# A change to a kernel

A Trainium2 kernel in Tile. Each change is traced through the code before it is run; then its result is given, and at the end why.

## The inputs

From the reference program:

~~~python
D_MODEL = 2048
BATCH = 1
SEQ = 512
DEPTH = 1
HEAD_DIM = 64
A_Q_HEADS = 12
A_KV_HEADS = 4
A_GROUP = A_Q_HEADS // A_KV_HEADS
WINDOW = 128
BLOCK = 128
B_HEADS = 12
C_HEADS = 4
C_HEAD_DIM = 128
MEM_TOKENS = 256
N_BRANCHES = 3
A_WIDTH = A_Q_HEADS * HEAD_DIM
A_KV_WIDTH = A_KV_HEADS * HEAD_DIM
B_WIDTH = B_HEADS * HEAD_DIM
C_WIDTH = C_HEADS * C_HEAD_DIM
EPS = 1e-6
NEG = -1e30
IN_SIZES = (A_WIDTH, A_KV_WIDTH, A_KV_WIDTH, A_WIDTH,
            B_WIDTH, B_WIDTH, B_WIDTH, B_WIDTH, B_HEADS,
            C_WIDTH, C_WIDTH,
            N_BRANCHES * D_MODEL)
IN_WIDTH = sum(IN_SIZES)
IN_OFFSETS = tuple(int(o) for o in np.cumsum(IN_SIZES)[:-1])
kernel_name = "hybrid_swa_fox_memory_gated_block"
_drawn_inputs = setup_inputs
def setup_inputs(seed: int = 0) -> dict:
    key = jax.random.key(seed)
    ks = jax.random.split(key, 20)
    f32 = jnp.float32
    nrm = lambda k, shape: jax.random.normal(k, shape, f32)
    return {
        "x": nrm(ks[0], (BATCH, SEQ, D_MODEL)),
        "mem": nrm(ks[1], (BATCH, MEM_TOKENS, D_MODEL)),
        "norm_gain": 1.0 + 0.02 * nrm(ks[2], (DEPTH, D_MODEL)),
        "mem_norm_gain": 1.0 + 0.02 * nrm(ks[3], (DEPTH, D_MODEL)),
        "w_in": nrm(ks[4], (DEPTH, D_MODEL, IN_WIDTH)) * D_MODEL ** -0.5,
        "b_forget": 3.0 + 0.5 * nrm(ks[5], (DEPTH, B_HEADS)),
        "q_gain_a": 1.0 + 0.02 * nrm(ks[6], (DEPTH, HEAD_DIM)),
        "k_gain_a": 1.0 + 0.02 * nrm(ks[7], (DEPTH, HEAD_DIM)),
        "sinks_a": 0.5 * nrm(ks[8], (DEPTH, A_Q_HEADS)),
        "q_gain_b": 1.0 + 0.02 * nrm(ks[9], (DEPTH, HEAD_DIM)),
        "k_gain_b": 1.0 + 0.02 * nrm(ks[10], (DEPTH, HEAD_DIM)),
        "q_gain_c": 1.0 + 0.02 * nrm(ks[11], (DEPTH, C_HEAD_DIM)),
        "k_gain_c": 1.0 + 0.02 * nrm(ks[12], (DEPTH, C_HEAD_DIM)),
        "w_mem_kv": nrm(ks[13], (DEPTH, D_MODEL, 2 * C_WIDTH)) * D_MODEL ** -0.5,
        "w_branch_a": nrm(ks[14], (DEPTH, A_WIDTH, D_MODEL)) * A_WIDTH ** -0.5,
        "w_branch_b": nrm(ks[15], (DEPTH, B_WIDTH, D_MODEL)) * B_WIDTH ** -0.5,
        "w_branch_c": nrm(ks[16], (DEPTH, C_WIDTH, D_MODEL)) * C_WIDTH ** -0.5,
        "w_out": nrm(ks[17], (DEPTH, D_MODEL, D_MODEL)) * D_MODEL ** -0.5,
    }
def setup_inputs(seed=0):
    import zlib
    import numpy as np
    out = dict(_drawn_inputs(seed))
    spreads = {}
    factors = {'norm_gain': 8.0,
     'mem_norm_gain': 8.0,
     'b_forget': 2.972,
     'q_gain_a': 8.0,
     'k_gain_a': 8.0,
     'sinks_a': 200.0,
     'q_gain_b': 8.0,
     'k_gain_b': 8.0,
     'q_gain_c': 8.0,
     'k_gain_c': 8.0}
    for name, (base, spread) in spreads.items():
        noise = np.random.default_rng([zlib.crc32(name.encode()), seed]).standard_normal(out[name].shape)
        drawn = base * np.exp(spread * noise) if base else spread * noise
        out[name] = __import__('jax').numpy.asarray(drawn.astype(out[name].dtype))
    for name, factor in factors.items():
        out[name] = (out[name] * factor).astype(out[name].dtype)
    return out
~~~

## The kernel

This version passes the check below. Parts that the changes do not touch are left out, as marked.

~~~python
import heapq
import itertools
from contextlib import ExitStack
import numpy as np
import concourse.bass as bass
import concourse.tile as tile
from concourse import mybir
from concourse._compat import with_exitstack
from concourse.masks import make_identity
F32 = mybir.dt.float32
F32R = mybir.dt.float32r
AF = mybir.ActivationFunctionType
ALU = mybir.AluOpType
AX = mybir.AxisListType
PSUM = bass.MemoryType.PSUM
P = 128
D = 2048
S = 512
M = 256
KT = D // P
NT = S // P
# ... lines 22 to 25 left out
QC, ZC, GATE = 5132, 5644, 6156
UK = 2
# ... lines 28 to 30 left out
BASES_C = (10, 18, 26, 34)
STEPS_B = (-11, -8, -4, -2, 0, 1, 1.5, 2.5, 3, 5, 12, 12.5, 14, 15.5)
STEPS_A = (-6, -5, 0, -1.5, 6.5, 8, 11)
STEPS_C = (-7, -5, 0.5, 1, 6.5, 8, 11)
@with_exitstack
def tile_hybrid_block(ctx, tc, xT, x, memT, mem, ng, mng, w_in, b_forget, gqa, gka, sinks, gqb, gkb, gqc, gkc,
                      w_mem, w_a, w_b, w_c, w_out, relm, out):
    nc = tc.nc
    ve, ac, po, pe, sy = nc.vector, nc.scalar, nc.gpsimd, nc.tensor, nc.sync
# ... lines 40 to 46 stand in the diff
    ident = cp.tile([P, P], F32, name="ident")
# ... lines 48 to 58 stand in the diff
    mngt = cp.tile([P, KT], F32, name="mngt")
    ac.dma_start(out=ngt, in_=ng)
    gains = {}
    mhalf = cp.tile([P, 8], F32, name="mhalf")
    po.memset(mhalf, -0.5)
    ac.activation(relt[:, :8], mhalf, AF.Exp)
    def late_constants():
        sy.dma_start(out=mngt, in_=mng)
        sy.dma_start(out=bfor, in_=b_forget.partition_broadcast(P))
        sy.dma_start(out=nsink, in_=sinks.partition_broadcast(P))
        later(20, lambda: po.tensor_scalar(nsink, nsink, -1.0, None, op0=ALU.mult))
        sy.dma_start(out=relt, in_=relm)
# ... lines 71 to 83 left out
    rstd, rstd2, mrstd = rstds[:, 0:NT], rstds[:, NT:2 * NT], rstds[:, 2 * NT:2 * NT + 2]
    cq = cp.tile([P, NT, 12], F32, name="cq")
    cdram = nc.dram_tensor("c_rows", (12, S), F32, kind="Internal").ap()
    ysd = {n: nc.dram_tensor(f"ys_{n}", (k * P, S), F32, kind="Internal").ap() for n, k in (("A", 6), ("B", 6), ("C", 4))}
    gdr = [nc.dram_tensor(f"gates_{i}", (S, D), F32, kind="Internal").ap() for i in range(3)]
# ... lines 89 to 91 left out
    clock = [0.0]
    def at_slot(t, f):
        heapq.heappush(agenda, (t, next(seq), f))
    def later(dt, f):
        at_slot(clock[0] + dt, f)
# ... lines 97 to 102 left out
    def flush():
        assert not chains
        while agenda:
            heapq.heappop(agenda)[2]()
    chains, chain_end = [], [0.0]
# ... lines 108 to 129 left out
    def w_tile(which, dtype=F32R):
# ... lines 131 to 133 left out
        raw = w_tile("a", F32)
# ... lines 135 to 145 left out
        res = []
# ... lines 147 to 149 left out
            def low(i=i, hi=hi, lo=lo):
                ve.tensor_sub(lo[:, :n], raw[:, i, :n], f32(hi[:, :n]))
# ... lines 152 to 158 left out
        return ps.tile([P, 512], F32, tag="pj", bufs=4, name=name)
# ... lines 160 to 165 left out
        def add(self, name, segs, kind, act, nkt, evac, pre=None):
            banks = {}
            nu = nkt if kind == "mem" else nkt // UK
            for u in range(nu):
                self.units.append((name, segs, kind, act, evac, pre, u, nu, banks))
# ... lines 171 to 234 left out
    st = Stream()
    def act_x(u):
        return ah[u], al[u]
    tok = tc.tile_pool(name="tok", bufs=1)
    tokp = tok.__enter__()
    early = tc.tile_pool(name="early", bufs=1)
# ... lines 241 to 249 left out
        raw, h, l = w_tile("a", F32), w_tile("b"), w_tile("c")
        t = earlyp.tile([P, UK, S], F32, tag="xraw", bufs=3, name="xraw0")
        res = []
# ... lines 253 to 268 left out
        sy.dma_start(out=t, in_=xT[u * UK * P:(u + 1) * UK * P, :].rearrange("(k p) n -> p k n", p=P))
# ... lines 270 to 297 left out
        ss = earlyp.tile([P, 2, 2], F32, name="ss_m")
# ... lines 299 to 302 left out
        def finish():
            v = earlyp.tile([P, 2], F32, name="v_m")
            ve.tensor_tensor(v, ss[:, :, 0], ss[:, :, 1], op=ALU.add)
            ve.tensor_scalar(v, v, 1.0 / D, EPS, op0=ALU.mult, op1=ALU.add)
            power(mrstd, v, 2)
# ... lines 308 to 311 left out
        return tokp.tile([P, NT, n], F32, tag=tag, bufs=bufs, name=name)
    def normalise(t, nh, hd, name, wait, bare=None):
        n = nh * hd
        r = cp.tile([P, 3, 8], F32, tag="nr", bufs=4, name=f"nr_{name}")
        ss, v, rs = (r[:, i, :nh] for i in range(3))
# ... lines 317 to 329 left out
        later(wait, square)
        later(wait + 3, scale)
    toks = {}
    klt, kcnt = [], [0]
    def evac_qk(key, tag, n, hd, bufs, scale=rstd, nt=NT, after=None, wait=0.5):
        nh = n // hd
        state = {}
        def f(b, pb, c0=0):
            if after is not None:
                after(b, pb)
            if b == 0:
                state["t"] = tokp.tile([P, nt, n], F32, tag=tag, bufs=bufs, name=f"t_{key}")
            t = state["t"]
            if scale is None:
                ac.copy(t[:, b, :], pb[:, c0:c0 + n])
            else:
                ac.activation(t[:, b, :], pb[:, c0:c0 + n], AF.Copy, scale=scale[:, b:b + 1])
            normalise(t[:, b, :], nh, hd, f"{key}{b}", wait, b if scale is None else None)
            if b == nt - 1:
                toks[key] = t
        return f
    def evac_v(key, nh):
        state = {}
        def f(b, pb, c0=0):
            if b == 0:
                state["v"] = tokp.tile([P, NT, nh, P], F32R, tag="V", bufs=1, name=f"V_{key}")
            v = state["v"]
            n = nh * 64
            src = pb[:, c0:c0 + n].rearrange("p (h d) -> p h d", d=64)
            ac.activation(v[:, b, :, 0:64], src, AF.Copy, scale=rstd[:, b:b + 1])
            ve.scalar_tensor_tensor(out=v[:, b, :, 64:128], in0=src, scalar=rstd[:, b:b + 1],
                                    in1=f32(v[:, b, :, 0:64]), op0=ALU.mult, op1=ALU.subtract)
            if b == NT - 1:
                toks[key] = v
# ... lines 364 to 366 left out
        ve.scalar_tensor_tensor(out=fl[:, b, :], in0=pb[:, 384:396], scalar=rstd[:, b:b + 1], in1=bfor,
                                op0=ALU.mult, op1=ALU.add)
# ... lines 369 to 398 left out
        rows = earlyp.tile([12, S], F32, name="f_rows")
# ... lines 400 to 403 left out
        ve.tensor_tensor_scan(cr, rows, zero, 0.0, op0=ALU.add, op1=ALU.add)
        sy.dma_start(out=cdram, in_=cr)
# ... lines 406 to 415 left out
    at = Attn()
    def tbank(name):
        return ps.tile([P, 512], F32, tag="T", bufs=2, name=name)
    def sbank(name):
        return ps.tile([P, 512], F32, tag="S", bufs=2, name=name)
    def avbank(name):
        return ps.tile([P, 512], F32, tag="T", bufs=2, name=name)
# ... lines 423 to 427 left out
    def q_stack(tb, half, g, name, n=S):
        q = at.p.tile([P, S], F32R, tag="Q", bufs=3, name=name)
# ... lines 430 to 435 left out
        kh = at.p.tile([P, S], F32R, tag="KH", bufs=3, name=name)
# ... lines 437 to 446 left out
        def low():
            ve.tensor_tensor(dst_lo, src, f32(dst_hi), op=ALU.subtract)
            release("T")
        later(0.5, low)
    def pv_out(av, dst, half, name):
        def copy():
            tmp = tokp.tile([P, 512], F32, tag="sc", bufs=2, name=name)
            ac.copy(tmp[0:64, :], av[64:128, :])
            later(1, lambda: add(tmp))
        def add(tmp):
            ve.tensor_tensor(dst, av[0:64, :], tmp[0:64, :], op=ALU.add)
            release("T")
# ... lines 459 to 496 left out
                s["hi"] = at.p.tile([P, 1280], F32R, tag="PH", bufs=1, name=f"phB{h}")
                s["lo"] = at.p.tile([P, 1280], F32R, tag="PL", bufs=1, name=f"plB{h}")
# ... lines 499 to 526 left out
    def head_A(h, kv):
# ... lines 528 to 531 left out
                bi = s["bi"] = at.p.tile([P, S], F32, tag="bias", bufs=2, name=f"biA{h}")
                po.tensor_scalar(bi[:, :256], relt, -float(slopes[h]), None, op0=ALU.mult)
                p = at.p.tile([P, 1280], F32, tag="P", bufs=2, name=f"pA{h}")
# ... lines 535 to 550 left out
        def s2(g):
            pv = s["p"]
            if g == 0:
                s["hi"] = at.p.tile([P, 1280], F32R, tag="PH", bufs=1, name=f"phA{h}")
                s["lo"] = at.p.tile([P, 1280], F32R, tag="PL", bufs=1, name=f"plA{h}")
# ... lines 556 to 565 left out
        def s3():
            q, kh, kl, v, hv = kv()
            av = avbank(f"avA{h}")
# ... lines 569 to 574 left out
        def done():
# ... lines 576 to 579 left out
    def head_C(h, kv):
        s = {}
        def s1(pr):
            qh, ql, kh, kl, vh, vl = kv()
            if pr == 0:
                p = at.p.tile([P, 1280], F32, tag="P", bufs=2, name=f"pC{h}")
# ... lines 586 to 597 left out
            for i in (2 * pr, 2 * pr + 1):
                later(0.5, lambda i=i: ac.activation(pv[:, i, :], sb[:, i % 2, :], AF.Exp, bias=nm[:, i % 2:i % 2 + 1],
                                                     scale=1.0, accum_out=den[:, i:i + 1]))
                later(2, lambda i=i: scaled(pv[:, i, :], den, i))
        def s2(j):
            pv = s["p"]
            if j == 0:
                s["hi"] = at.p.tile([P, 1280], F32R, tag="PH", bufs=1, name=f"phC{h}")
                s["lo"] = at.p.tile([P, 1280], F32R, tag="PL", bufs=1, name=f"plC{h}")
# ... lines 607 to 609 left out
            split(s["hi"][:, j * S:(j + 1) * S], s["lo"][:, j * S:(j + 1) * S], tb)
        def s3():
            qh, ql, kh, kl, vh, vl = kv()
            av = avbank(f"avC{h}")
            c = slice(h * P, (h + 1) * P)
            n = 0
            for j in range(2):
                ph, pl = s["hi"][:, j * S:(j + 1) * S], s["lo"][:, j * S:(j + 1) * S]
                for a, m in ((vh[:, j, c], ph), (vh[:, j, c], pl), (vl[:, j, c], ph)):
# ... lines 619 to 631 stand in the diff
        o = STEPS_C
        return [(o[2], ["P"], lambda: s1(0)), (o[3], [], lambda: (s1(1), done())), (o[4], ["T", "PT"], lambda: s2(0)),
                (o[5], ["T"], lambda: (s2(1), release("P"))), (o[6], ["T"], lambda: (s3(), release("PT")))]
    def plan(bases, heads):
        t0 = clock[0]
        for base, steps in zip(bases, heads, strict=True):
            Chain(t0 + base, steps)
    def heads_B(part):
        cache = {}
        def prep(pr, which):
            if which == "q":
                cb = at.p.tile([P, 2, S], F32, tag="cb", bufs=2, name=f"cb{part}{pr}")
# ... lines 644 to 647 left out
            src = toks[f"{which}B{part}"]
# ... lines 649 to 652 left out
        def mk(hl):
# ... lines 654 to 656 left out
            pre = [(STEPS_B[0], ["T", "Q", "Q", "cb"], lambda: prep(hl // 2, "q")),
# ... lines 658 to 660 left out
    def heads_A():
        qc_, kc_ = {}, {}
        def prep_q(h):
            part, pr = h // 6, (h % 6) // 2
# ... lines 665 to 667 left out
        def prep_k(g):
            tk = heads_T(toks["kA"], (g // 2) * P, NT, f"tkA{g}")
            kc_[g] = k_stack(tk, g % 2, gains["ka"], f"kA{g}")
            later(1, lambda: release("T"))
        def mk(h):
# ... lines 673 to 675 left out
            pre = [(STEPS_A[0], ["T", "Q", "Q"], lambda: prep_q(h))] if h % 2 == 0 else []
# ... lines 677 to 679 left out
    def heads_C():
# ... lines 681 to 683 left out
            qh = at.p.tile([P, S], F32R, tag="Q", bufs=3, name=f"qhC{h}")
            ql = at.p.tile([P, S], F32R, tag="Q", bufs=3, name=f"qlC{h}")
# ... lines 686 to 690 left out
        def prep_k(h):
            tk = heads_T(toks["mk"], h * P, 2, f"tkC{h}")
            kh = at.p.tile([P, S], F32R, tag="KH", bufs=3, name=f"khC{h}")
            kl = at.p.tile([P, S], F32R, tag="KH", bufs=3, name=f"klC{h}")
# ... lines 695 to 699 left out
        def mk(h):
# ... lines 701 to 704 left out
    def two(f, g, split_at):
        def e(b, pb):
            f(b, pb, 0)
            g(b, pb, split_at)
        return e
    def b_chunks(part):
        c = part * 384
        st.add(f"qB{part}", [(w_in, QB + c, 384)], "tok", act_x, KT,
               evac_qk(f"qB{part}", "tq", 384, 64, 2, **({} if part else {"scale": None, "wait": 12})),
# ... lines 714 to 721 left out
    for part in range(2):
        st.add(f"qA{part}", [(w_in, QA + part * 384, 384)], "tok", act_x, KT, evac_qk(f"qA{part}", "tq", 384, 64, 2))
    st.add("kvA", [(w_in, KA, 512)], "tok", act_x, KT, two(evac_qk("kA", "tk", 256, 64, 1), evac_v("vA", 4), 256))
    n_p3 = len(st.units)
    mact = {}
    def load_m(k0):
        if k0 == 0:
            mem_acts(0)
        if k0 % 2 == 1 and k0 + 1 < KT:
            mem_acts((k0 + 1) // 2)
    def mem_acts(u):
# ... lines 733 to 740 stand in the diff
            ac.activation(h[:, k, :], tv[:, k, :], AF.Copy, scale=g)
            later(0.5, lambda: ve.scalar_tensor_tensor(out=l[:, k, :], in0=tv[:, k, :], scalar=g, in1=f32(h[:, k, :]),
                                                       op0=ALU.mult, op1=ALU.subtract))
        for k in range(UK):
            if u == 0:
# ... lines 746 to 752 stand in the diff
            ev_mk(b, pb)
# ... lines 754 to 760 stand in the diff
                                op0=ALU.mult, op1=ALU.subtract)
# ... lines 762 to 877 stand in the diff
                self.done[what] += 1
# ... lines 879 to 886 stand in the diff
    def raw_tile():
        wcnt[0] += 1
        return gp[0].tile([P, 4, 512], F32, tag="raw", bufs=3, name=f"rawl{wcnt[0]}")
    def halves():
        n = wcnt[0]
        return ((w_tile("a"), w_tile("c")), (w_tile("b"), gp[0].tile([P, 2, 512], F32R, tag="wd", bufs=2, name=f"wd{n}")))
    def mm(count, *args, **kw):
        pe.matmul(*args, **kw)
        count[0] += 1
        if count[0] % 3 == 0:
            tick()
    class Product:
        def __init__(self, dram, c, u, second, banks, done, pre=None):
            self.dram, self.c, self.u, self.second, self.banks, self.done, self.pre = dram, c, u, second, banks, done, pre
        def load(self):
            w, c, k = self.dram, self.c, 2 * self.u * P
            if self.pre is not None:
# ... lines 904 to 1008 stand in the diff
    n_gates = len(late.units)
    BR = (("B", w_b, 3, 1, 0), ("A", w_a, 3, 0, 3), ("C", w_c, 2, 2, 6))
    y_split = {}
    y_acc = {}
    def plan_ys():
        def one(br, p, q):
            xs = source(p, ysd[br], f"y{br}")
            def two():
                h = cp.tile([P, UK, S], F32R, tag=f"ah{q}", name=f"ysh{q}")
                l = cp.tile([P, UK, S], F32R, tag=f"al{q}", name=f"ysl{q}")
                parts(h, l, xs, 1)
                y_split[q] = (h, l)
            later(3, two)
        n = 0
        for br, w, npair, gi, base in BR:
            for p in range(npair):
                later(2.5 * n, lambda br=br, p=p, q=base + p: one(br, p, q))
                n += 1
    ucnt = [0]
    class Branch:
        def __init__(self, cg, bi, p, banks, g):
            self.cg, self.bi, self.p, self.banks, self.g = cg, bi, p, banks, g
        def load(self):
            br, w, npair, gi, base = BR[self.bi]
            self.raw = raw_tile()
            sy.dma_start(out=self.raw[:, 0:2, :],
                         in_=w[self.p * 2 * P:(self.p + 1) * 2 * P, self.cg * 512:(self.cg + 1) * 512]
# ... lines 1036 to 1044 stand in the diff
                    t = r_tile(f"g{br}")
                    sy.dma_start(out=t, in_=gdr[gi][i * 2 * P:(i + 1) * 2 * P, self.cg * 512:(self.cg + 1) * 512]
                                 .rearrange("(b p) n -> p b n", p=P))
                    self.g[2 * i], self.g[2 * i + 1] = t[:, 0, :], t[:, 1, :]
        def run(self):
            br, w, npair, gi, base = BR[self.bi]
# ... lines 1051 to 1060 stand in the diff
                c = slice(b * P, (b + 1) * P)
                for k in range(2):
                    for i, (x, wt) in enumerate(((xh, self.hi), (xl, self.hi), (xh, self.lo))):
                        mm(count, self.banks[b], x[:, k, c], wt[:, k, :], start=(first and k == 0 and i == 0),
                           stop=(last and k == 1 and i == 2))
# ... lines 1066 to 1077 stand in the diff
            y = y_acc[b]
# ... lines 1079 to 1097 stand in the diff
            def out():
# ... lines 1099 to 1112 stand in the diff
            for p in range(npair):
                late.units.append(Branch(cg, bi, p, banks, g))
    n_branch = len(late.units)
# ... lines 1116 to 1125 stand in the diff
        for k in range(lo, hi):
            st.run(k)
    manual = tc.manual_schedule(engines={mybir.EngineType.PE, mybir.EngineType.DVE, mybir.EngineType.Activation, mybir.EngineType.Pool})
    manual.__enter__()
    wz = earlyp.tile([P, S], F32R, name="wz")
    ve.memset(rstdb, 0.0)
    ve.tensor_copy(wz, rstdb)
    wb = tbank("warm_up")
    for _ in range(5):
        pe.matmul(wb, wz[:, :P], wz, start=True, stop=True)
    st.load(1)
# ... lines 1137 to 1141 left out
    run(8, n_p1)
    early.__exit__(None, None, None)
    atp = tc.tile_pool(name="at", bufs=1)
    at.p = atp.__enter__()
    for e in range(2):
        kt = at.p.tile([P, S], F32R, name=f"kl{e}", tag=f"kl{e}")
        po.memset(f32(kt[64:128, :]), 0.0)
        klt.append(kt)
    plan(BASES_B[0], heads_B(0))
    run(n_p1, n_p2)
# ... lines 1152 to 1175 stand in the diff
def kernel(**inputs):
    import concourse.bacc as bacc
    from concourse.bass_utils import run_bass_kernel_spmd
    def layer(n):
        return np.asarray(inputs[n])[0]
    xi, mi = layer("x"), layer("mem")
    rel = np.arange(P)[:, None] + P - np.arange(2 * P)[None, :]
    relm = np.where((rel >= 0) & (rel < P), rel, 1e33).astype(np.float32)
    vals = {
        "xT": xi.T, "x": xi, "memT": mi.T, "mem": mi,
        "ng": layer("norm_gain").reshape(KT, P).T, "mng": layer("mem_norm_gain").reshape(KT, P).T,
# ... lines 1187 to 1195 left out
    for n in _NAMES:
        a = np.ascontiguousarray(vals[n])
        arrays[f"in_{n}_dram"] = a
        args[n] = nc.dram_tensor(f"in_{n}_dram", a.shape, mybir.dt.from_np(a.dtype), kind="ExternalInput").ap()
# ... lines 1200 to 1204 left out
~~~

## The check

Each version is built for the chip and then run in the instruction-level simulator with its race detector on. The run must end, and the outputs must be finite and agree with the reference within bounds. A version can fail by a data race, a semaphore race, a deadlock, NaN or inf, wrong values, a read of memory that it has not written, or a refusal by the build. The simulator fills memory that was never written with NaN and refuses most reads of bytes that still belong to an earlier tile. Tile gives a tile its slot at its first write; tiles of one tag take their slots in the order in which the code first writes them, while other ready work may be reordered; a deadlock over slots is found when the kernel is built.

## Change 1, to the kernel above

~~~diff
--- before.py
+++ after.py
@@ -40,7 +40,8 @@
     cp = ctx.enter_context(tc.tile_pool(name="cp", bufs=1))
     yp = ctx.enter_context(tc.tile_pool(name="yp", bufs=1))
     wp = ctx.enter_context(tc.tile_pool(name="wp", bufs=2))
-    ps = ctx.enter_context(tc.tile_pool(name="ps", bufs=1, space=PSUM))
+    psp = tc.tile_pool(name="ps", bufs=1, space=PSUM)
+    ps = psp.__enter__()
     def f32(ap):
         return ap.bitcast(F32)
     cp.tile([P, 96], F32, name="lead")
@@ -48,11 +49,13 @@
     make_identity(nc, ident)
     ah = [cp.tile([P, UK, S], F32R, name=f"ah{i}", tag=f"ah{i}") for i in range(KT // UK)]
     al = [cp.tile([P, UK, S], F32R, name=f"al{i}", tag=f"al{i}") for i in range(KT // UK)]
-    def y_pair(n, name):
-        return yp.tile([P, 2, S], F32, tag=f"ys{n}", name=name)
-    ys = {br: [y_pair(n + i, f"ys{br}{i}") for i in range(k)] for br, n, k in (("B", 0, 3), ("A", 3, 3), ("C", 6, 2))}
+    def place(n, name, dtype=F32):
+        return yp.tile([P, 2, S], dtype, tag=f"ys{n}", name=name)
+    ys = {}
     def ysv(br, i):
-        return ys[br][i // 2][:, i % 2, :]
+        if (br, i // 2) not in ys:
+            ys[br, i // 2] = place({"B": 0, "A": 3, "C": 6}[br] + i // 2, f"ys{br}{i // 2}")
+        return ys[br, i // 2][:, i % 2, :]
     rstdb = cp.tile([P, S], F32, name="rstdb")
     relt = cp.tile([P, 256], F32, name="relt")
     ngt = cp.tile([P, KT], F32, name="ngt")
@@ -619,13 +622,7 @@
                     pe.matmul(av, a, m, start=(n == 0), stop=(n == 5))
                     n += 1
             y = ysv("C", h)
-            if ("C", h - h % 2) in ahead:
-                def mul():
-                    ve.tensor_tensor(y, av, y, op=ALU.mult)
-                    sy.dma_start(out=ysd["C"][h * P:(h + 1) * P, :], in_=y)
-                later(1, mul)
-            else:
-                later(1, lambda: ac.copy(y, av))
+            later(1, lambda: ac.copy(y, av))
             later(1, lambda: release("T"))
         def done():
             release("Q", "Q", "KH", "KH")
@@ -733,8 +730,8 @@
         t = tokp.tile([P, 512], F32, tag="sc", bufs=2, name=f"mraw{u}")
         tv = t.rearrange("p (k n) -> p k n", k=UK)
         sy.dma_start(out=tv, in_=memT[u * UK * P:(u + 1) * UK * P, :].rearrange("(k p) n -> p k n", p=P))
-        h = at.p.tile([P, S], F32R, tag="KH", bufs=3, name=f"mh{u}").rearrange("p (k n) -> p k n", k=UK)
-        l = at.p.tile([P, S], F32R, tag="Q", bufs=3, name=f"ml{u}").rearrange("p (k n) -> p k n", k=UK)
+        hl = place(6 + u % 2, f"mhl{u}", F32R)
+        h, l = (hl[:, i, :].rearrange("p (k n) -> p k n", k=UK) for i in range(2))
         mact[u] = (h, l)
         def part(k):
             g = mngt[:, u * UK + k:u * UK + k + 1]
@@ -746,7 +743,7 @@
                 part(k)
             else:
                 later(1 + 0.5 * k, lambda k=k: part(k))
-    ev_mk = evac_qk("mk", "tk", 512, 128, 1, scale=mrstd, nt=2, wait=3)
+    ev_mk = evac_qk("mk", "tkC", 512, 128, 1, scale=mrstd, nt=2, wait=3)
     mvs = {}
     def evac_m(b, pb):
         if b < 2:
@@ -754,7 +751,7 @@
             return
         t = b - 2
         if t == 0:
-            mvs["v"] = tokp.tile([P, 2, 2, 512], F32R, tag="V", bufs=1, name="V_C")
+            mvs["v"] = tokp.tile([P, 2, 2, 512], F32R, tag="VC", bufs=1, name="V_C")
         v = mvs["v"]
         ac.activation(v[:, 0, t, :], pb, AF.Copy, scale=mrstd[:, t:t + 1])
         ve.scalar_tensor_tensor(out=v[:, 1, t, :], in0=pb, scalar=mrstd[:, t:t + 1], in1=f32(v[:, 0, t, :]),
@@ -762,116 +759,109 @@
         if t == 1:
             toks["mv"] = (v[:, 0], v[:, 1])
     ev_c = [evac_qk(f"qC{i}", "tq", 256, 128, 2) for i in range(2)]
-    zorder = (("B", 0), ("B", 2), ("B", 4), ("C", 0), ("A", 0), ("A", 2), ("A", 4), ("C", 2))
+    zorder = (("B", 0), ("B", 2), ("B", 4), ("A", 0), ("A", 2), ("A", 4), ("C", 0), ("C", 2))
     zcol = {"A": ZA, "B": ZB, "C": ZC}
-    ahead = {("C", 0)}
     def evac_z(c):
-        state, fin, mul = {}, [], []
+        state, mul = {}, []
         def f(b, pb):
             br, i = zorder[2 * c + b // 2]
             e = b % 2
-            y = ys[br][i // 2]
+            ysv(br, i)
+            y = ys[br, i // 2]
             if e == 0:
-                state[b] = (at.p.tile([P, 2, S], F32, tag="cb", bufs=2, name=f"z{br}{i}") if c < 3
-                            else y_pair(b // 2, f"z{br}{i}"))
+                state[b] = (at.p.tile([P, 2, S], F32, tag="cb", bufs=2, name=f"z{br}{i}") if c < 2
+                            else place(b // 2, f"z{br}{i}"))
             z = state[b - e]
-            pre = (br, i) in ahead
-            ve.tensor_tensor(y[:, e, :] if pre else z[:, e, :], pb, rstdb, op=ALU.mult)
+            ve.tensor_tensor(z[:, e, :], pb, rstdb, op=ALU.mult)
             if e == 0:
                 return
-            if not pre:
-                later(0.5, lambda: ve.tensor_tensor(y, y, z, op=ALU.mult))
-            fin.append(lambda: ac.activation(z, y if pre else z, AF.Sigmoid))
+            later(0.5, lambda: ve.tensor_tensor(y, y, z, op=ALU.mult))
             def last():
                 ve.tensor_tensor(y, y, z, op=ALU.mult)
-                if not pre:
-                    sy.dma_start(out=ysd[br][i * P:(i + 2) * P, :].rearrange("(k p) n -> p k n", p=P), in_=y)
-            mul.append(last)
+                sy.dma_start(out=ysd[br][i * P:(i + 2) * P, :].rearrange("(k p) n -> p k n", p=P), in_=y)
+            mul.append((z, last))
             if b == 3:
-                later(1, lambda: [g() for g in fin])
-                later(4, mul[0])
-                later(5, mul[1])
+                later(1, lambda: [ac.activation(z, z, AF.Sigmoid) for z, _ in mul])
+                later(4, mul[0][1])
+                later(5, mul[1][1])
         return f
     def add_z(c):
         segs = [(w_in, zcol[br] + i * P, 2 * P) for br, i in zorder[2 * c:2 * c + 2]]
         st.add(f"z{c}", segs, "chan", act_x, KT, evac_z(c))
     add_z(0)
-    add_z(1)
+    st.add("mem", [(w_mem, 0, 512)], "mem", lambda u: tuple(a[:, u % UK:u % UK + 1, :] for a in mact[u // UK]), KT,
+           evac_m, load_m)
     st.add("qC", [(w_in, QC, 512)], "tok", act_x, KT, two(ev_c[0], ev_c[1], 256))
     n_p4 = len(st.units)
-    st.add("mem", [(w_mem, 0, 512)], "mem", lambda u: tuple(a[:, u % UK:u % UK + 1, :] for a in mact[u // UK]), KT,
-           evac_m, load_m)
-    n_pm = len(st.units)
-    for c in range(2, 4):
+    for c in range(1, 4):
         add_z(c)
     n_p5 = len(st.units)
     gp = []
     NP = KT // 2
-    b_hi, b_lo = {}, {}
-    a_hi, a_lo = {}, {}
-    FIRST = (("M4", 2, 1), ("M7", 1, 2), ("M1", 0, 3))
-    SECOND = (("M2", 3, 1), ("M3", 0, 2), ("M6", 1, 0), ("M5", 2, 3))
-    GOES = {"M1": ((0, 0, 1), (1, 1, 1)), "M4": ((0, 0, 1), (1, 0, 1)), "M7": ((0, 0, 1),), "M2": ((1, 0, 1), (1, 1, -1)),
-            "M3": ((0, 1, 1), (1, 1, 1)), "M5": ((0, 0, -1), (0, 1, 1)), "M6": ((1, 1, 1),)}
+    ax, ay = {}, {}
+    FIRST = (("P1", 0, 0), ("P5", 1, 1), ("P6", 2, 3), ("P4", 3, 2))
+    SECOND = (("P2", 1, 0), ("P7", 0, 2), ("P3", 2, 1))
     def tiles_of(t):
         return slice(t * P, (t + 1) * P), slice(2 * P + t * P, 2 * P + (t + 1) * P)
     ring = {"xs": 0, "R": 0}
-    def xs_tile(name, places=(3, 4)):
+    def xs_tile(name):
         ring["xs"] += 1
-        return y_pair(places[ring["xs"] % len(places)], f"{name}_{ring['xs']}")
+        return place(3 + ring["xs"] % 2, f"{name}_{ring['xs']}")
     def r_tile(name):
         ring["R"] += 1
-        return y_pair((0, 1, 2, 6)[ring["R"] % 4], f"{name}_{ring['R']}")
-    def source(u, dram, name, *places):
-        xs = xs_tile(name, *places)
+        return place((0, 1, 2, 6)[ring["R"] % 4], f"{name}_{ring['R']}")
+    def fetch_x(xs, u, dram):
         sy.dma_start(out=xs, in_=dram[u * 2 * P:(u + 1) * 2 * P, :].rearrange("(k p) n -> p k n", p=P))
+    def source(u, dram, name):
+        xs = xs_tile(name)
+        fetch_x(xs, u, dram)
         return xs
     def blocks(xs):
         return xs.rearrange("p k (t n) -> p (k t) n", t=2)
     def parts(hi, lo, src, dt=0.5):
         ac.copy(hi, src)
         later(dt, lambda: ve.tensor_tensor(lo, src, f32(hi), op=ALU.subtract))
-    def b_tiles(u, name):
-        b_hi[u] = gp[0].tile([P, 3, 256], F32R, tag=f"bh{u}", name=f"bh{name}{u}")
-        b_lo[u] = gp[0].tile([P, 3, 256], F32R, tag=f"bl{u}", name=f"bl{name}{u}")
-        return b_hi[u], b_lo[u]
-    def a_tiles(u, name):
-        a_hi[u] = cp.tile([P, 4, 256], F32R, tag=f"ah{u}", name=f"ch{name}{u}")
-        a_lo[u] = cp.tile([P, 4, 256], F32R, tag=f"al{u}", name=f"cl{name}{u}")
-        return a_hi[u], a_lo[u]
-    def combine_first(u, xs, name):
-        b = blocks(xs)
-        h, l = b_tiles(u, name)
-        parts(h[:, 2, :], l[:, 2, :], b[:, 3, :])
-        po.tensor_tensor(b[:, 0:3:2, :], b[:, 0:3:2, :], b[:, 3:4, :].to_broadcast([P, 2, 256]), op=ALU.subtract)
-        later(0.5, lambda: parts(h[:, 0:2, :], l[:, 0:2, :], b[:, 0:3:2, :]))
-    def combine_second(u, xs, name):
-        b = blocks(xs)
-        h, l = a_tiles(u, name)
-        po.tensor_tensor(b[:, 3, :], b[:, 1, :], b[:, 3, :], op=ALU.subtract)
-        po.tensor_tensor(b[:, 1:3, :], b[:, 1:3, :], b[:, 0:1, :].to_broadcast([P, 2, 256]), op=ALU.subtract)
-        later(1, lambda: parts(h, l, b, 1))
-    def combine_both(u, xs, name):
-        b = blocks(xs)
-        bh, bl = b_tiles(u, name)
-        h, l = a_tiles(u, name)
-        def one():
-            po.tensor_tensor(b[:, 0:3, :], b[:, 0:3, :], b[:, 3:4, :].to_broadcast([P, 3, 256]), op=ALU.subtract)
-        def two():
-            parts(bh[:, 0:2, :], bl[:, 0:2, :], b[:, 0:3:2, :])
-            parts(h[:, 3, :], l[:, 3, :], b[:, 1, :])
-        def three():
-            po.tensor_tensor(b[:, 1:3, :], b[:, 1:3, :], b[:, 0:1, :].to_broadcast([P, 2, 256]), op=ALU.subtract)
-        parts(h[:, 0, :], l[:, 0, :], b[:, 0, :])
-        parts(bh[:, 2, :], bl[:, 2, :], b[:, 3, :])
-        later(0.5, one)
-        later(2, two)
-        later(3, three)
-        later(4, lambda: parts(h[:, 1:3, :], l[:, 1:3, :], b[:, 1:3, :]))
+    def x_tiles(u, name):
+        ax[u] = tuple(cp.tile([P, 4, 256], F32R, tag=f"a{p}{u}", name=f"x{p}{name}{u}") for p in "hl")
+        return ax[u]
+    def y_tiles(u, name):
+        ay[u] = tuple(gp[0].tile([P, 3, 256], F32R, tag=f"b{p}{u}", name=f"y{p}{name}{u}") for p in "hl")
+        return ay[u]
+    def add(out, a, b):
+        ve.tensor_tensor(out, a, b, op=ALU.add)
+    def sub(out, a, b):
+        ve.tensor_tensor(out, a, b, op=ALU.subtract)
+    def combine_x(u, xs, name):
+        a, b, c, d = (blocks(xs)[:, i, :] for i in range(4))
+        add(b, b, d)
+        sub(c, b, a)
+        parts(*x_tiles(u, name), blocks(xs), 1)
+    def combine_y(u, xs, name):
+        a, b, c, d = (blocks(xs)[:, i, :] for i in range(4))
+        add(d, b, d)
+        sub(d, d, a)
+        sub(d, c, d)
+        sub(b, a, b)
+        parts(*y_tiles(u, name), blocks(xs)[:, 1:4, :], 1)
+    def combine_both(u, xs, s, name, dx):
+        bl = blocks(xs)
+        a, b, c, d = (bl[:, i, :] for i in range(4))
+        add(s[:, 0, :], b, d)
+        sub(s[:, 1, :], s[:, 0, :], a)
+        sub(b, a, b)
+        def first():
+            h, l = x_tiles(u, name)
+            parts(h[:, 0:4:3, :], l[:, 0:4:3, :], bl[:, 0:4:3, :])
+            parts(h[:, 1:3, :], l[:, 1:3, :], s, 1)
+            later(1, second)
+        def second():
+            sub(d, c, s[:, 1, :])
+            parts(*y_tiles(u, name), bl[:, 1:4, :])
+        later(dx, first)
     class Late:
         def __init__(self):
             self.units = []
-            self.done = {"load": 0, "sums": 0, "split": 0}
+            self.done = {"load": 0, "sums": 0, "early": 0, "split": 0}
         def step(self, what, i):
             while self.done[what] <= min(i, len(self.units) - 1):
                 getattr(self.units[self.done[what]], what)()
@@ -879,8 +869,9 @@
         def run(self, lo, hi):
             for i in range(lo, hi):
                 self.step("load", i + 3)
-                self.step("sums", i + 2)
                 self.step("split", i + 1)
+                later(0.5, lambda: self.step("sums", i + 2))
+                later(2, lambda: self.step("early", i + 2))
                 self.units[i].run()
     late = Late()
     wcnt = [0]
@@ -904,105 +895,132 @@
                 self.pre(self.u)
             self.raw = raw = raw_tile()
             if self.second:
-                sy.dma_start(out=raw[:, 1:3, :], in_=w[k:k + P, c:c + 1024].rearrange("p (a n) -> p a n", a=2))
-                sy.dma_start(out=raw[:, 3, :], in_=w[k + P:k + 2 * P, c + 512:c + 1024])
+                sy.dma_start(out=raw[:, 0:2, :], in_=w[k + P:k + 2 * P, c:c + 1024].rearrange("p (a n) -> p a n", a=2))
+                sy.dma_start(out=raw[:, 2, :], in_=w[k:k + P, c + 512:c + 1024])
             else:
-                sy.dma_start(out=raw[:, 0:3:2, :], in_=w[k + P:k + 2 * P, c:c + 1024].rearrange("p (a n) -> p a n", a=2))
-                sy.dma_start(out=raw[:, 1, :], in_=w[k:k + P, c:c + 512])
+                sy.dma_start(out=raw[:, 0:2, :], in_=w[k:k + P, c:c + 1024].rearrange("p (a n) -> p a n", a=2))
+                sy.dma_start(out=raw[:, 2:4, :], in_=w[k + P:k + 2 * P, c:c + 1024].rearrange("p (a n) -> p a n", a=2))
         def sums(self):
-            raw = self.raw
+            b = [self.raw[:, i, :] for i in range(4)]
             if self.second:
-                po.tensor_tensor(raw[:, 0:3:2, :], raw[:, 1:3, :], raw[:, 2:4, :], op=ALU.add)
+                sub(b[2], b[1], b[2])
             else:
-                ve.tensor_tensor(raw[:, 3, :], raw[:, 1, :], raw[:, 2, :], op=ALU.subtract)
-                po.tensor_tensor(raw[:, 1:3, :], raw[:, 1:3, :], raw[:, 0:1, :].to_broadcast([P, 2, 512]), op=ALU.add)
+                sub(b[1], b[1], b[0])
+                sub(b[3], b[3], b[1])
+                sub(b[2], b[3], b[2])
+            self.w, self.halves = {}, []
+        def half(self, n):
+            hi, lo = halves()[n]
+            some = sorted(wa for m, xa, wa in (SECOND if self.second else FIRST)[2 * n:2 * n + 2])
+            k = len(some)
+            src = self.raw[:, some[0]:some[-1] + 1:max(some[-1] - some[0], 1), :]
+            ac.copy(hi[:, :k, :], src)
+            for i, wa in enumerate(some):
+                self.w[wa] = (hi[:, i, :], lo[:, i, :])
+            return lambda: ve.tensor_tensor(lo[:, :k, :], src, f32(hi[:, :k, :]), op=ALU.subtract)
+        def early(self):
+            self.low = self.half(0)
         def split(self):
-            self.w = {}
-            order = SECOND if self.second else FIRST
-            for n, (hi, lo) in enumerate(halves()):
-                some = [wa for m, xa, wa in order[2 * n:2 * n + 2]]
-                step = some[-1] - some[0]
-                src = self.raw[:, some[0]:some[-1] + 1:step or 1, :]
-                k = len(some)
-                ac.copy(hi[:, :k, :], src)
-                later(0.5 + 0.5 * n, lambda hi=hi, lo=lo, src=src, k=k: ve.tensor_tensor(
-                    lo[:, :k, :], src, f32(hi[:, :k, :]), op=ALU.subtract))
-                for i, wa in enumerate(some):
-                    self.w[wa] = (hi[:, i, :], lo[:, i, :])
+            self.low()
+            later(1.5, self.half(1))
         def run(self):
             u = self.u
-            xh, xl = (a_hi[u], a_lo[u]) if self.second else (b_hi[u], b_lo[u])
+            xh, xl = ay[u] if self.second else ax[u]
             count = [0]
-            for m, xa, wa in (SECOND if self.second else FIRST):
+            for n, (m, xa, wa) in enumerate(SECOND if self.second else FIRST):
                 hi, lo = self.w[wa]
                 for t in range(2):
-                    if u == 0:
-                        tag = {"M2": "T", "M1": "S", "M5": "S"}.get(m, "pj")
-                        self.banks[m, t] = ps.tile([P, 512], F32, tag=tag, bufs=4 if tag == "pj" else 2,
-                                                   name=f"{m}_{wcnt[0]}_{t}")
+                    if u == 0 and m != "P2":
+                        tag = TAGS[(n + self.banks["turn"]) % 4]
+                        self.banks[m, t] = gp[1].tile([P, 512], F32, tag=tag, name=f"{m}_{wcnt[0]}_{t}")
+                        if m == "P1":
+                            self.banks["P2", t] = self.banks[m, t]
                     o = self.banks[m, t]
                     c = slice(t * P, (t + 1) * P)
                     for i, (x, w) in enumerate(((xh, hi), (xl, hi), (xh, lo))):
-                        mm(count, o, x[:, xa, c], w, start=(u == 0 and i == 0), stop=(u == NP - 1 and i == 2))
+                        mm(count, o, x[:, xa, c], w, start=(u == 0 and i == 0 and m != "P2"), stop=(u == NP - 1 and i == 2))
                     if u == NP - 1:
                         self.done(m, t, o)
-    def strassen(w, c, pre_first, finish, swap=False, seeds=None):
-        R, seen = {}, set()
-        def result(h, t):
-            if (h, t) not in R:
-                R[h, t] = r_tile("R")
-            return R[h, t]
-        def seed():
-            for t in range(2):
+    TAGS = ("b0", "b1", "b2", "b3")
+    turns = [2]
+    def strassen(w, c, finish, resid=None):
+        R, X = {}, {}
+        def ev(m, t, o):
+            if m == "P1":
                 for h in range(2):
-                    sy.dma_start(out=result(h, t), in_=seeds[tiles_of(t)[h], c:c + 1024].rearrange("p (a n) -> p a n", a=2))
-                    seen.update({(h, t, 0), (h, t, 1)})
-        def ev(m, t, o):
-            for h, col, sign in GOES[m]:
-                r = result(h, t)[:, col, :]
-                if (h, t, col) not in seen:
-                    seen.add((h, t, col))
-                    if sign > 0:
-                        ac.copy(r, o)
-                    else:
-                        ac.activation(r, o, AF.Copy, scale=-1.0)
+                    R[h, t] = r_tile("R")
+                ac.copy(R[0, t][:, 0, :], o)
+                return
+            (c11, c12), (c21, c22) = (tuple(R[h, t][:, i, :] for i in range(2)) for h in range(2))
+            if m == "P5":
+                R["P5", t] = o
+            elif m == "P6":
+                add(c21, o, c11)
+                add(c12, R["P5", t], c21)
+            elif m == "P4":
+                sub(c21, c21, o)
+                if resid is not None:
+                    later(4 + 3 * t, lambda: add(c22, c12, X[1, t][:, 1, :]))
+                    later(5 + 3 * t, lambda: (add(c12, c12, X[0, t][:, 1, :]), add(c21, c21, X[1, t][:, 0, :])))
+            elif m == "P2":
+                if resid is None:
+                    ac.copy(c11, o)
                 else:
-                    ve.tensor_tensor(r, r, o, op=ALU.add if sign > 0 else ALU.subtract)
-            if m == ("M1" if swap else "M5"):
-                finish(t, R[0, t], R[1, t])
-        first, second = {}, {}
-        for g in ((True, False) if swap else (False, True)):
+                    add(c11, o, X[0, t][:, 0, :])
+            elif m == "P7":
+                add(c22, o, c12 if resid is None else c22)
+                add(c21, o, c21)
+                finish(1, t, R[1, t])
+            else:
+                add(c12, o, c12)
+                finish(0, t, R[0, t])
+        def load_resid():
+            for n in range(4):
+                h, t = n % 2, n // 2
+                X[h, t] = place((5, 7, 3, 4)[n], f"res{c}_{n}")
+                sy.dma_start(out=X[h, t], in_=resid[tiles_of(t)[h], c:c + 1024].rearrange("p (a n) -> p a n", a=2))
+        banks = {"turn": turns[0]}
+        turns[0] += 3
+        first, second = banks, banks
+        for g in (False, True):
             for u in range(NP):
-                pre = None if g else pre_first
-                if seeds is not None and u == 4 and not g:
-                    def pre(u, f=pre):
-                        if f is not None:
-                            f(u)
-                        seed()
-                late.units.append(Product(w, c, u, g, second if g else first, ev, pre))
-    def plan_x():
-        def one(u):
-            xs = source(u, xT, "x", (3, 4, 6))
+                pre = None
+                if resid is not None and g and u == 0:
+                    def pre(u):
+                        load_resid()
+                late.units.append(Product(w, c, u, g, banks, ev, pre))
+    def plan_x(left):
+        def one(u, xs, s, free_at):
+            fetch_x(xs, u, xT)
             def norm():
                 for k in range(2):
                     ve.scalar_tensor_tensor(out=xs[:, k, :], in0=xs[:, k, :], scalar=ngt[:, 2 * u + k:2 * u + k + 1],
                                             in1=rstdb, op0=ALU.mult, op1=ALU.mult)
             later(3.5, norm)
-            later(4.5, lambda: combine_both(u, xs, "x"))
+            later(4, lambda: combine_both(u, xs, s, "x", max(0.5, free_at - clock[0])))
+        def low(u, at):
+            t = raw_tile()
+            one(u, t[:, 0:2, :], t[:, 2, :].rearrange("p (k n) -> p k n", k=2), at)
+        def high(u, at):
+            n = 2 if u % 2 else 4
+            one(u, place(n, f"xs{u}"), place(n + 1, f"ss{u}")[:, 0, :].rearrange("p (k n) -> p k n", k=2), at)
+        t0 = left - 32
+        freed = [clock[0] + t0 + 4.5 + 4 * u for u in range(NP)]
+        starts = [t0 - 13, t0 - 9, t0 - 5, t0 - 1, t0 + 8, t0 + 20, t0 + 24.5, t0 + 28.5]
         for u in range(NP):
-            later(3 * u, lambda u=u: one(u))
-        for dt, what, i in ((4, "load", 0), (5, "load", 1), (7, "load", 2), (8, "sums", 0), (10, "sums", 1)):
-            later(dt, lambda what=what, i=i: late.step(what, i))
+            later(max(0, starts[u]), lambda u=u: (low if u < 3 else high)(u, freed[u]))
+        for dt, what, i in ((17, "load", 0), (20, "load", 1), (23, "load", 2), (26, "sums", 0), (28, "early", 0), (29, "sums", 1)):
+            later(t0 + dt, lambda what=what, i=i: late.step(what, i))
+        later(left - 1.5, lambda: late.step("split", 0))
+        later(left - 0.5, lambda: late.step("early", 1))
     def gates(gi, cpair):
         c = cpair * 1024
-        def finish(t, r0, r1):
+        def finish(h, t, r):
             def fin():
-                for h, r in enumerate((r0, r1)):
-                    ac.activation(r, r, AF.Sigmoid)
-                    rows = tiles_of(t)[h]
-                    ac.dma_start(out=gdr[gi][rows, c:c + 1024].rearrange("p (a n) -> p a n", a=2), in_=r)
-            later(1.5, fin)
-        strassen(w_in, GATE + gi * D + c, None, finish, swap=len(late.units) == 10 * NP)
+                ac.activation(r, r, AF.Sigmoid)
+                ac.dma_start(out=gdr[gi][tiles_of(t)[h], c:c + 1024].rearrange("p (a n) -> p a n", a=2), in_=r)
+            later(1, fin)
+        strassen(w_in, GATE + gi * D + c, finish)
     for gi in (1, 0, 2):
         for cpair in range(2):
             gates(gi, cpair)
@@ -1036,9 +1054,11 @@
                          .rearrange("(k p) n -> p k n", p=P))
         def sums(self):
             pass
+        def early(self):
+            pass
         def split(self):
             br, w, npair, gi, base = BR[self.bi]
-            (self.hi, self.lo), _ = halves()
+            self.hi, self.lo = halves()[0]
             parts(self.hi, self.lo, self.raw[:, 0:2, :], 1)
             if self.p == 0:
                 for i in range(2):
@@ -1051,10 +1071,9 @@
             xh, xl = y_split[base + self.p]
             first, last = self.p == 0, self.p == npair - 1
             if first:
+                self.banks["tags"] = tags = TAGS[2 * (ucnt[0] % 2):][:2]
                 for b in range(4):
-                    tag = "pj" if ucnt[0] % 2 == 0 else ("T", "T", "S", "S")[b]
-                    self.banks[b] = ps.tile([P, 512], F32, tag=tag, bufs=4 if tag == "pj" else 2, name=f"u{br}{self.cg}_{b}")
-                self.banks["tag"] = "pj" if ucnt[0] % 2 == 0 else "T"
+                    self.banks[b] = gp[1].tile([P, 512], F32, tag=tags[b // 2], name=f"u{br}{self.cg}_{b}")
                 ucnt[0] += 1
             count = [0]
             for b in range(4):
@@ -1066,12 +1085,12 @@
                 if last:
                     self.evac(b)
             if self.cg == 3 and last and self.bi < 2:
-                plan_y(self.bi)
+                plan_y(range(3 * self.bi, 3 * self.bi + 3))
         def evac(self, b):
             o, g = self.banks[b], self.g[b]
             if self.bi == 0:
                 if b % 2 == 0:
-                    y_acc["t"] = y_pair(5 + b, f"y{self.cg}{b}")
+                    y_acc["t"] = place(5 + b, f"y{self.cg}{b}")
                 y_acc[b] = y_acc["t"][:, b % 2, :]
                 ve.tensor_tensor(y_acc[b], o, g, op=ALU.mult)
                 return
@@ -1079,19 +1098,19 @@
             ve.tensor_tensor(g, o, g, op=ALU.mult)
             (ve if self.bi == 2 else po).tensor_tensor(y, y, g, op=ALU.add)
             if self.bi == 2 and b == 3:
-                flip(self.cg, dict(y_acc), self.banks["tag"])
-    def plan_y(part):
+                flip(self.cg, dict(y_acc), self.banks["tags"])
+    def plan_y(us):
         def one(u):
             xs = source(u, ytd, "t")
-            later(2.5, lambda: combine_second(u, xs, "y"))
-        for n in range(3):
-            later(2.5 * n, lambda u=3 * part + n: one(u))
-    def flip(cg, y, tag):
+            later(2.5, lambda: combine_x(u, xs, "y"))
+        for n, u in enumerate(us):
+            later(2.5 * n, lambda u=u: one(u))
+    def flip(cg, y, tags):
         def pair(q):
             u = 2 * cg + q
             banks = []
             for j in range(2):
-                bank = ps.tile([P, 512], F32, tag=tag, bufs=4 if tag == "pj" else 2, name=f"yt{u}_{j}")
+                bank = gp[1].tile([P, 512], F32, tag=tags[q], name=f"yt{u}_{j}")
                 for b in range(4):
                     pe.transpose(bank[:, b * P:(b + 1) * P], y[b][:, (2 * q + j) * P:(2 * q + j + 1) * P], ident)
                 banks.append(bank)
@@ -1099,14 +1118,13 @@
                 xs = xs_tile(f"yT{u}")
                 for j in range(2):
                     ac.copy(xs[:, j, :], banks[j])
-                if cg == 3:
-                    combine_both(u, xs, "y")
-                    return
                 sy.dma_start(out=ytd[u * 2 * P:(u + 1) * 2 * P, :].rearrange("(k p) n -> p k n", p=P), in_=xs)
-                later(2, lambda: combine_first(u, xs, "y"))
+                later(1.5, lambda: combine_y(u, xs, "y"))
             later(0.5, out)
         later(1.5, lambda: pair(0))
         later(4, lambda: pair(1))
+        if cg == 3:
+            later(9, lambda: plan_y((6, 7)))
     for cg in range(4):
         for bi, (br, w, npair, gi, base) in enumerate(BR):
             banks, g = {}, {}
@@ -1116,10 +1134,9 @@
     def outputs(cpair):
         c = cpair * 1024
         cols = slice(c, c + 1024)
-        def finish(t, r0, r1):
-            for h, r in enumerate((r0, r1)):
-                (ac if h else sy).dma_start(out=out[tiles_of(t)[h], cols].rearrange("p (a n) -> p a n", a=2), in_=r)
-        strassen(w_out, c, None, finish, seeds=x)
+        def finish(h, t, r):
+            (ac if h else sy).dma_start(out=out[tiles_of(t)[h], cols].rearrange("p (a n) -> p a n", a=2), in_=r)
+        strassen(w_out, c, finish, resid=x)
     for cpair in range(2):
         outputs(cpair)
     def run(lo, hi):
@@ -1152,24 +1169,26 @@
     plan(BASES_B[1], heads_B(1))
     run(n_p2, n_p3)
     plan(BASES_A, heads_A())
-    run(n_p3, n_pm)
+    run(n_p3, n_p4)
     plan(BASES_C, heads_C())
-    k = n_pm
-    while k < n_p5 and (chains or k < n_pm + 10 or clock[0] < chain_end[0] + 1.5):
+    k = n_p4
+    while k < n_p5 - 8 and (chains or k < n_p4 + 10 or clock[0] < chain_end[0] + 1.5):
         run(k, k + 1)
         k += 1
+    assert not chains
     atp.__exit__(None, None, None)
     tok.__exit__(None, None, None)
     with tc.tile_pool(name="gp", bufs=1) as pool:
         gp.append(pool)
-        plan_x()
-        run(k, n_p5 - 1)
-        later(1.5, lambda: late.step("split", 0))
-        run(n_p5 - 1, n_p5)
-        late.run(0, n_gates - 8)
-        plan_ys()
-        late.run(n_gates - 8, len(late.units))
-        flush()
+        plan_x(4 * (n_p5 - k))
+        run(k, n_p5)
+        psp.__exit__(None, None, None)
+        with tc.tile_pool(name="pl", bufs=2, space=PSUM) as pool:
+            gp.append(pool)
+            late.run(0, n_gates - 8)
+            plan_ys()
+            late.run(n_gates - 8, len(late.units))
+            flush()
         manual.__exit__(None, None, None)
 _NAMES = ["xT", "x", "memT", "mem", "ng", "mng", "w_in", "b_forget", "gqa", "gka", "sinks", "gqb", "gkb", "gqc", "gkc",
           "w_mem", "w_a", "w_b", "w_c", "w_out", "relm"]
~~~

### Trace

1. The hunks in order.
- `ps` becomes `psp`, entered by hand.
- `ys` tiles become lazy through `place`, tags `ys0` to `ys7` in `yp`.
- Head C always copies `av` to `y`.
- `mem_acts` moves its halves from `KH`/`Q` to `ys6`/`ys7`.
- `ev_mk` takes tag `tkC` and `V_C` takes tag `VC`, both in `tok`.
- `zorder`, `evac_z` and the unit order change, with `mem` now before `qC`.
- Strassen's form is replaced by one with P1 to P7. This touches `ax`, `ay`, `combine_*`, `Product`, `ev`, X tiles and PSUM tags `b0` to `b3` in a pool `pl`.
- `Late.run` gains `early`; `plan_x`, `Branch`, `flip`, `plan_y` and `outputs` follow.
- The driver closes `psp` before it opens `pl`.

2. Algebra of the first group. `blocks(xs)` gives a=A11, b=A21, c=A12, d=A22, since k is the contraction half and t the token half. `combine_x` makes b=A21+A22=S1 and c=S1-A11=S2. The weights are b0=B11, b1=B12, b2=B21, b3=B22. `sums` makes b1=B12-B11, b3=B22-b1, b2=b3-B21. FIRST then gives P1=A11·B11, P5=S1·T1, P6=S2·T2 and P4=A22·T4. These are Winograd's products.

3. Second group. `combine_y` makes d=A12-S2 and b=A11-A21, and stores blocks 1:4 as (S3, A12, S4). The raw tile holds B21, B22, B12, and `sub(b[2], b[1], b[2])` gives B22-B12. `("P2", 1, 0)` is A12·B21, `("P7", 0, 2)` is S3·T3 and `("P3", 2, 1)` is S4·B22. All agree.

4. Results in `ev`. c21=P1+P6, c12=c21+P5, c21-=P4, c22=P7+c12, c21+=P7, and c12+=P3 last. C11 is P1+P2. The residual enters each block once: c11 at P2, c22, c12 and c21 through the `later` calls after P4. Those run within 8 slots, while P7's evacuation is a whole second group away, roughly 24 slots. Closed by `later(5 + 3 * t, ...)`.

5. Does P2 really add onto P1? `self.banks["P2", t] = self.banks[m, t]` shares the bank, and `m != "P2"` in `start` keeps the flag off. The Trainium skill's PSUM page says a matmul without `first_mm` accumulates where the bit is set, that engine reads leave the bits alone, and that a synchronised read of a partial sum is allowed. P1's `ac.copy` is such a read. By these rules the sum is right on the chip.

6. Banks. With `turn`=2, P1 takes b2, P5 b3, P6 b0, P4 b1. P7 takes b3 after P5 was read in P6's `add(c12, R["P5", t], c21)`; P3 takes b0. The next product has turn 5, so P1 takes b1, P4's tag, already consumed. Two slots for t=0,1 on four tags make 8 banks, so `ps` must be gone first, and `psp.__exit__` precedes it. Whether a late evacuation of the `z3` bank falls after that exit depends on `Stream` lines left out.

7. SBUF in the attention phase. `tok` and `at` are open together, on top of `cp`, `yp` and `wp`. Before the change `V_C` shared tag `V` and `t_mk` shared tag `tk`. Both now have their own tags, and no tag of `tok` or `at` is dropped: `Q`, `KH` and `cb` keep 3, 3 and 2 buffers. `tkC` is [P,2,512] F32, 4096 B; `VC` is [P,2,2,512] F32R, 8192 B. Growth is 12288 B. The question is whether that room exists.

8. Bytes per partition from visible shapes.
- `cp`: lead 384, ident 512, `ah`/`al` 16×4096=65536, rstdb 2048, relt 1024, ngt and mngt 128, mhalf 32, cq 192, nr 384. Total 70240.
- `yp`: 8×4096=32768. Running 103008.
- `wp`: tags a, b, c. Its tile maker is left out, but `halves` uses two rows of 512 from each, so 4096 each, and the pool has `bufs=2`. That is 24576. Running 127584.
- `tok`: tq 2×6144=12288; tk 6144 if the 384-wide B keys use it (4096 from `kA` alone); V for six heads 4·6·128·4=12288; sc 2×2048=4096. Old total 34816. Running 162400.
- `at`: Q 6144, KH 6144, PH 5120, PL 5120, P 10240, bias 4096, cb 8192, kl 4096. Total 49152. Running 211552.

9. The limit. The Trainium skill's SBUF page gives 224 KiB active less 16 KiB of descriptor scratch, about 208 KiB, or 212992 B. The old sum 211552 fits with 1440 B to spare, which agrees with the given kernel passing. The new sum is 211552+12288=223840, over by 10848 B. Counting only 4096 for tk leaves 221792, still over by 8800. Hidden tiles can only add.

10. Could the estimate be loose? `wp` is inferred: single buffers on all three tags would save 12288 B, which contradicts the pool's `bufs=2` unless overridden out of sight. V's six heads follow from `c = part * 384` in `b_chunks`, six heads of 64 per part. Could `early`'s closing help? `early.__exit__` precedes `at`'s entry and is not in the sum. The lazy `ys` tiles use the same eight tags, so `yp` does not shrink.

11. Late phase. `gp` holds raw 3×8192=24576, wd 2×4096=8192 and `bh`/`bl` 16×3072=49152, so 81920. With 127584 that is 209504. It fits and is unchanged, since X and R use `place` tags.

12. Mem halves in `ys6`/`ys7`. `place(6 + u % 2, ...)` is followed by head C's `ysv("C", h)` on the same tags, after `mem` has run. `ysv` creates them at first use, and `run(n_p3, n_p4)` comes before `plan(BASES_C, ...)`. Order holds.

13. Late y split. `x_tiles` for u=0..2 reuses `ah0..2` after branch B's last unit at `cg == 3`, and u=3..5 after A's. u=6,7 come from `later(9, lambda: plan_y((6, 7)))`, and combine at about 11.5 and 14 slots after the flip is planned. Product u=6 starts 24 slots in, at 24 matmuls per unit. Enough room.

14. Weighing. The algebra and the tag rotation hold. The fault met first is space: tags `tkC` and `VC` add 12288 B to a phase with about 1.4 KB free. The build should find no room for the `at` pool beside `tok`. The residual doubt is the unseen `wp` tile maker and hidden stream evacuations. The forecast is a refusal by the build.

Verdict before the run: the build refuses it (chance of passing: 13 in 100).

### Result

The version deadlocked.

~~~text
DeadlockException: Deadlock detected!
Tile res0_0_12812 (needed by I-12813, InstDMACopy from kernel.py::981) is waiting for a slot of tag 'ys5' of pool 'yp' (bufs=1); all of that tag's slots are held by y30_12254.
Tile res0_1_12814 (needed by I-12815, InstDMACopy from kernel.py::981) is waiting for a slot of tag 'ys7' of pool 'yp' (bufs=1); all of that tag's slots are held by y32_12269.
Tile yt7_0_12605 (needed by I-12606, InstMatmult from kernel.py::1115) is waiting for a slot of tag 'b3' of pool 'pl' (bufs=2); all of that tag's slots are held by P4_135_0_12590, P4_135_1_12601.
Tile res0_3_12818 (needed by I-12819, InstDMACopy from kernel.py::981) is waiting for a slot of tag 'ys4' of pool 'yp' (bufs=1); all of that tag's slots are held by t_23_12688.
Tile rawl138_12721 (needed by I-12722, InstDMACopy from kernel.py::901) is waiting for a slot of tag 'raw' of pool 'gp' (bufs=3); all of that tag's slots are held by rawl135_12533, rawl136_12615, rawl137_12670.
If the tiles on a line above must be live at the same time, raise bufs= for their tag or give some of them another tag.
  line 1220, in kernel: with tile.TileContext(nc) as tc:
~~~

## Why change 1 failed

Another version passed the same check. Against the failing version:

~~~diff
--- before.py
+++ after.py
@@ -930,15 +930,13 @@
             for n, (m, xa, wa) in enumerate(SECOND if self.second else FIRST):
                 hi, lo = self.w[wa]
                 for t in range(2):
-                    if u == 0 and m != "P2":
+                    if u == 0:
                         tag = TAGS[(n + self.banks["turn"]) % 4]
                         self.banks[m, t] = gp[1].tile([P, 512], F32, tag=tag, name=f"{m}_{wcnt[0]}_{t}")
-                        if m == "P1":
-                            self.banks["P2", t] = self.banks[m, t]
                     o = self.banks[m, t]
                     c = slice(t * P, (t + 1) * P)
                     for i, (x, w) in enumerate(((xh, hi), (xl, hi), (xh, lo))):
-                        mm(count, o, x[:, xa, c], w, start=(u == 0 and i == 0 and m != "P2"), stop=(u == NP - 1 and i == 2))
+                        mm(count, o, x[:, xa, c], w, start=(u == 0 and i == 0), stop=(u == NP - 1 and i == 2))
                     if u == NP - 1:
                         self.done(m, t, o)
     TAGS = ("b0", "b1", "b2", "b3")
@@ -961,12 +959,9 @@
                 sub(c21, c21, o)
                 if resid is not None:
                     later(4 + 3 * t, lambda: add(c22, c12, X[1, t][:, 1, :]))
-                    later(5 + 3 * t, lambda: (add(c12, c12, X[0, t][:, 1, :]), add(c21, c21, X[1, t][:, 0, :])))
+                    later(5 + 3 * t, lambda: (add(R[0, t], R[0, t], X[0, t]), add(c21, c21, X[1, t][:, 0, :])))
             elif m == "P2":
-                if resid is None:
-                    ac.copy(c11, o)
-                else:
-                    add(c11, o, X[0, t][:, 0, :])
+                add(c11, o, c11)
             elif m == "P7":
                 add(c22, o, c12 if resid is None else c22)
                 add(c21, o, c21)
@@ -981,7 +976,6 @@
                 sy.dma_start(out=X[h, t], in_=resid[tiles_of(t)[h], c:c + 1024].rearrange("p (a n) -> p a n", a=2))
         banks = {"turn": turns[0]}
         turns[0] += 3
-        first, second = banks, banks
         for g in (False, True):
             for u in range(NP):
                 pre = None
@@ -1122,7 +1116,7 @@
                 later(1.5, lambda: combine_y(u, xs, "y"))
             later(0.5, out)
         later(1.5, lambda: pair(0))
-        later(4, lambda: pair(1))
+        later(4 if cg < 3 else 1.5, lambda: pair(1))
         if cg == 3:
             later(9, lambda: plan_y((6, 7)))
     for cg in range(4):
~~~

The cycle is between `yt7_0` and the two `P4_135` banks on tag `b3`. The rule comes from the code and the message: `bufs=2` gives two slots per tag, and `manual_schedule` keeps PE in the written order.

The last branch takes its tags in its first unit, at `ucnt[0]` = 11, so `TAGS[2 * (ucnt[0] % 2):][:2]` is `b2`, `b3`, and `pair(1)` of the flip asks for `b3`. Six gate products raise `turns` from 2 to 20, so the first output product puts P1, P5, P6, P4 on `b0`, `b1`, `b2`, `b3`.

`later(4, lambda: pair(1))` fires while that product's first unit runs. The ids show both P4 tiles first written before I-12606. They are consumed only by the evacuations at `u == NP - 1`, which need matmuls behind I-12606 on PE. The transpose waits for P4, and P4's end waits for the transpose.

The other lines are likely consequences: `y30` and `y32` are still to be read by `pair(1)`, so `res0_0` and `res0_1` wait. `t_23` and the raw tiles likely wait on work behind the stopped queues.

The repair's `later(4 if cg < 3 else 1.5, lambda: pair(1))` writes the transposes before P4's first matmul. It cures the cycle by removing it from the order. For `cg < 3` the next branch uses the other two tags, which protects `later(4)` there.

On a chip. The build stops while the instructions are being ordered, so no program exists and nothing reaches a chip.

The trace in hindsight. The forecast was right that the version fails and wrong about the fault: it named a lack of space. Step 6 rotated tags only among the products. No step set `bank = gp[1].tile([P, 512], F32, tag=tags[q], name=f"yt{u}_{j}")` against the first output product; step 13 followed the last flip's data and timing without its banks. Step 14's statement that the tag rotation holds is therefore false once the flip's transposes are counted.

Three facts that follow from the printed code would have shown it: `ucnt[0]` = 11, a turn of 20, and P4 starting after 18 of the unit's 24 matmuls. The size of a tick is not printed, but `plan_x(4 * (n_p5 - k))` suggests four slots per unit, which puts P4 near slot 3, before `later(4)`.

Steps 8 to 10 and 14 are false as a space verdict. The 12288 B of growth is correctly added, but the 1440 B of room rests on an inferred `wp` size and on the page's 16 KiB of descriptor scratch, and was treated as decisive. The build got as far as ordering instructions, and the passing version keeps `tkC` and `VC`, so that second fault does not exist. Where the space estimate went wrong cannot be told from the printed lines.

To carry over. When delayed transposes share rotating PSUM tags with long accumulations, work out the tags at each change of phase and check that the delayed first write does not come while all of that tag's slots are held by banks whose evacuations need matmuls behind it on PE. Do not base a refusal on a space total that has an unprinted term larger than its margin.
